# A change to a kernel

A Trainium2 kernel in Tile. Each change is traced through the code before it is run; then its result is given, and at the end why.

## The inputs

From the reference program:

~~~python
D_MODEL = 1024
BATCH = 1
SEQ = 256
DEPTH = 2
GRID_W = 64
CTX_LEN = 256
HEAD_DIM = 64
NA_HEADS = 8
NA_WIN_R = 8
NA_WIN_C = 16
NA_QBLK_C = 16
NA_KBAND_C = 32
FN_GROUPS = 8
FN_GROUP_DIM = 64
WA_HEADS = 8
WA_KV_HEADS = 2
WA_WINDOW = 128
WA_BLOCK = 128
D_FF = 2816
N_BRANCH = 3
N_MOD = 9
ROPE_BASE = 10000.0
EPS = 1e-6
NEG_INF = -1e30
NA_W = NA_HEADS * HEAD_DIM
FN_W = FN_GROUPS * FN_GROUP_DIM
WA_QW = WA_HEADS * HEAD_DIM
WA_KVW = WA_KV_HEADS * HEAD_DIM
BRANCH_W = NA_W
O_NA_K = NA_W
O_NA_V = 2 * NA_W
O_FN = 3 * NA_W
O_WA_Q = O_FN + FN_W
O_WA_K = O_WA_Q + WA_QW
O_WA_V = O_WA_K + WA_KVW
O_GATE = O_WA_V + WA_KVW
P_IN = O_GATE + N_BRANCH * D_MODEL
kernel_name = "hybrid_natten_fnet_swa_prefix_dit"
_drawn_inputs = setup_inputs
def setup_inputs(seed: int = 0) -> dict:
    key = jax.random.key(seed)
    ks = jax.random.split(key, 19)
    D = D_MODEL
    def nrm(k, shape, scale):
        return jax.random.normal(k, shape, jnp.float32) * scale
    return {
        "x": nrm(ks[0], (BATCH, SEQ, D), 1.0),
        "c": nrm(ks[1], (BATCH, D), 1.0),
        "ctx": nrm(ks[2], (BATCH, CTX_LEN, D), 1.0),
        "c_ctx": nrm(ks[3], (D,), 1.0),
        "w_ada": nrm(ks[4], (DEPTH, D, N_MOD * D), D ** -0.5),
        "b_ada": nrm(ks[5], (DEPTH, N_MOD * D), 0.02),
        "g_ffn1": 1.0 + nrm(ks[6], (DEPTH, D), 0.02),
        "ffn1_w13": nrm(ks[7], (DEPTH, D, 2 * D_FF), D ** -0.5),
        "ffn1_w2": nrm(ks[8], (DEPTH, D_FF, D), D_FF ** -0.5),
        "g_mix": 1.0 + nrm(ks[9], (DEPTH, D), 0.02),
        "w_in": nrm(ks[10], (DEPTH, D, P_IN), D ** -0.5),
        "na_bias": nrm(ks[11], (DEPTH, NA_HEADS, 2 * NA_WIN_R - 1, 2 * NA_WIN_C - 1), 0.1),
        "wa_sink": nrm(ks[12], (DEPTH, WA_HEADS), 1.0),
        "w_br": nrm(ks[13], (DEPTH, N_BRANCH, BRANCH_W, D), BRANCH_W ** -0.5),
        "w_out": nrm(ks[14], (DEPTH, D, D), D ** -0.5),
        "g_ffn2": 1.0 + nrm(ks[15], (DEPTH, D), 0.02),
        "ffn2_w13": nrm(ks[16], (DEPTH, D, 2 * D_FF), D ** -0.5),
        "ffn2_w2": nrm(ks[17], (DEPTH, D_FF, D), D_FF ** -0.5),
        "g_final": 1.0 + nrm(ks[18], (D,), 0.02),
    }
def setup_inputs(seed=0):
    import zlib
    import numpy as np
    out = dict(_drawn_inputs(seed))
    spreads = {}
    factors = {'g_ffn1': 4.955,
     'g_mix': 5.431,
     'na_bias': 8.0,
     'wa_sink': 8.0,
     'g_ffn2': 5.591,
     'g_final': 2.904}
    for name, (base, spread) in spreads.items():
        noise = np.random.default_rng([zlib.crc32(name.encode()), seed]).standard_normal(out[name].shape)
        drawn = base * np.exp(spread * noise) if base else spread * noise
        out[name] = jnp.asarray(drawn.astype(out[name].dtype))
    for name, factor in factors.items():
        out[name] = (out[name] * factor).astype(out[name].dtype)
    return out
~~~

## The kernel

This version passes the check below.

~~~python
from contextlib import ExitStack
import numpy as np
import concourse.bass as bass
from concourse import mybir
F32 = mybir.dt.float32
F32R = mybir.dt.float32r
AF = mybir.ActivationFunctionType
ALU = mybir.AluOpType
PSUM = bass.MemoryType.PSUM
D = 1024
KD = D // 128
DEPTH = 2
NLAT = 256
NCTX = 256
NT = NLAT + NCTX
DFF = 2816
KH = DFF // 2 // 128
HD = 64
GRID_W = 64
ROWS = NLAT // GRID_W
WIN_R = 8
WIN_C = 16
WINDOW = 128
O_NA_Q, O_NA_K, O_NA_V, O_FN, O_WA_Q, O_WA_K, O_WA_V, O_GATE = (
    0, 512, 1024, 1536, 2048, 2560, 2688, 2816)
EPS = 1e-6
NEG = -1e30
SUB = 8
N_SUB = 424
N_ACT = 60
TAIL = 3
FOLD = (1, 2, 3)
EARLY_GATES = 6, 12
DUES = [[0.76, 0.237, 2.231, 2.747, 2.824, 1.036, 0.573, 0.572, 1, 7.458],
        [0.8, 0.9, 1.044, 1.349, 1.9, 0.994, 0.21, 0.494, 2, 5.963]]
class Weights:
    def __init__(self, nc, src, raw_p, w_p):
        self.nc, self.src, self.raw_p, self.w_p = nc, src, raw_p, w_p
        self.order, self.pos = [], 0
        self.loaded = self.n_hi = self.n_lo = 0
        self.raw, self.hi, self.lo = {}, {}, {}
        self.on_tile = None
        self.lo_engine = nc.vector
        self.ahead = 1
    def load_to(self, n):
        while self.loaded < min(n, N_SUB):
            t = self.raw_p.tile([128, SUB * 128], F32, tag="raw", name="raw")
            self.nc.sync.dma_start(out=t, in_=self.src[self.loaded])
            self.raw[self.loaded] = t
            self.loaded += 1
    def hi_to(self, n):
        while self.n_hi < min(n, N_SUB):
            i = self.n_hi
            self.load_to(i + 1)
            wh = self.w_p.tile([128, SUB * 128], F32R, tag="w", name="wh")
            self.nc.scalar.activation(out=wh, in_=self.raw[i], func=AF.Copy)
            self.hi[i] = wh
            self.n_hi += 1
    def lo_to(self, n):
        while self.n_lo < min(n, N_SUB):
            i = self.n_lo
            self.hi_to(i + 1)
            wl = self.w_p.tile([128, SUB * 128], F32R, tag="w", name="wl")
            self.lo_engine.tensor_tensor(out=wl, in0=self.raw.pop(i), in1=self.hi[i].bitcast(F32), op=ALU.subtract)
            self.lo[i] = wl
            self.n_lo += 1
    def align(self, n):
        while self.pos % n:
            self.next(None)
    def next(self, key, width=1):
        n, o = divmod(self.pos, SUB)
        assert o + width <= SUB
        if o == 0:
            self.hi.pop(n - 1, None)
            self.lo.pop(n - 1, None)
            self.lo_to(n + 1)
            self.hi_to(n + 1 + self.ahead)
            self.load_to(self.n_lo + 5)
        elif o == SUB // 2:
            self.lo_to(n + 1 + self.ahead)
        if self.on_tile and o % self.tile_step == 2:
            self.on_tile()
        self.order.append((key, width))
        self.pos += width
        s = slice(o * 128, (o + width) * 128)
        return self.hi[n][:, s], self.lo[n][:, s]
class Background:
    def __init__(self, em):
        self.em = em
        self.steps, self.at = [], 0
        self.done = {(0, 0), (0, 1)}
        self.loads, self.tiles, self.n_loaded = [], {}, 0
        for l in range(DEPTH):
            for g in range(9):
                if (l, g) in self.done:
                    continue
                nv = 2 if (l == 0 or g < 5) else 1
                for j in range(KD):
                    self.loads.append((l, g, j))
                    for v in range(nv):
                        self.steps.append((self._sum, (l, g, j, v, len(self.loads) - 1)))
                self.steps.append((self._fin, (l, g, nv)))
    def load_to(self, n):
        em = self.em
        while self.n_loaded < min(n, len(self.loads)):
            t = em.raw_p.tile([128, D], F32, tag="ada", name="ada", bufs=2)
            em.nc.sync.dma_start(out=t, in_=em.d["w_ada"][self.loads[self.n_loaded]])
            self.tiles[self.n_loaded] = t
            self.n_loaded += 1
    def _sum(self, l, g, j, v, i):
        self.load_to(i + 1)
        self.em.ada_sum(self.tiles[i], l, g, j, v)
        if self.steps[self.at][0] != self._sum or self.steps[self.at][1][4] != i:
            self.tiles.pop(i)
            self.load_to(i + 3)
        return True
    def _fin(self, l, g, nv):
        self.em.ada_finish(l, g, slice(0, nv), slice(0, KD))
        self.done.add((l, g))
    def step(self, n):
        while n > 0 and self.at < len(self.steps):
            f, a = self.steps[self.at]
            self.at += 1
            if f(*a):
                n -= 1
    def need(self, l, g):
        while (l, g) not in self.done:
            self.step(1)
class Norm:
    def __init__(self, em, l, g, n, ready=None):
        self.em, self.l, self.g, self.n, self.ready = em, l, g, n, ready
        self.r, self.sums, self.u, self.hn = {}, {}, {}, {}
        self.work, self.at, self.late = {}, 0, lambda: None
        vs = range(n // 256)
        self.order = [(v, k) for v in vs for k in range(KD)]
    def stage1(self, *vs):
        em, nc = self.em, self.em.nc
        ps = em.ps()
        n = 2 * len(vs)
        for i in range(n):
            s = slice(vs[0] * 256 + i * 128, vs[0] * 256 + (i + 1) * 128)
            nc.tensor.matmul(ps[:, i:i + 1], lhsT=em.ssq[:, s], rhs=em.mean, start=True, stop=em.sq7 is None)
            if em.sq7 is not None:
                nc.tensor.matmul(ps[:, i:i + 1], lhsT=em.sq7[:, s], rhs=em.mean, start=False, stop=True)
        t, r = em.small(), em.small()
        nc.vector.tensor_scalar(out=t[:, :n], in0=ps[:, :n], scalar1=EPS, scalar2=None, op0=ALU.add)
        nc.vector.reciprocal(out=r[:, :n], in_=t[:, :n])
        s = em.small()
        nc.scalar.activation(out=s[:, :n], in_=r[:, :n], func=AF.Sqrt)
        for i, v in enumerate(vs):
            self.sums[v] = s[:, 2 * i:2 * i + 2]
    def stage2(self, *vs):
        em = self.em
        ps = em.ps()
        for i, v in enumerate(vs):
            for j in range(2):
                c = slice(i * 256 + j * 128, i * 256 + (j + 1) * 128)
                em.nc.tensor.matmul(ps[:, c], lhsT=self.sums[v][:, j:j + 1].to_broadcast([128, 128]),
                                    rhs=em.ident, start=True, stop=True)
            self.r[v] = ps[:, i * 256:(i + 1) * 256]
    def _step(self, t):
        em, nc = self.em, self.em.nc
        sh, sc = em.mod[self.l, 3 * self.g], em.mod[self.l, 3 * self.g + 1]
        if t < len(self.order):
            v, k = self.order[t]
            s = slice(v * 256, (v + 1) * 256)
            if v == 0:
                self.u[k] = (em.act(), em.act())
            hs = em.tmp()[:, :256]
            nc.vector.scalar_tensor_tensor(out=hs, in0=self.r[v], scalar=sc[:, v, k:k + 1], in1=em.h[k][:, s],
                                           op0=ALU.mult, op1=ALU.mult)
            nc.scalar.activation(out=self.u[k][0][:, s], in_=hs, func=AF.Identity, bias=sh[:, v, k:k + 1])
            self.work[t] = hs
        if 0 <= t - 1 < len(self.order):
            v, k = self.order[t - 1]
            s = slice(v * 256, (v + 1) * 256)
            hi, lo = self.u[k]
            nc.vector.scalar_tensor_tensor(out=lo[:, s], in0=self.work.pop(t - 1), scalar=sh[:, v, k:k + 1],
                                           in1=hi[:, s].bitcast(F32), op0=ALU.add, op1=ALU.subtract)
    def _first(self, k):
        em, nc = self.em, self.em.nc
        hn, u32 = em.tmp(), em.tmp()
        nc.gpsimd.tensor_tensor(out=hn, in0=em.h[k], in1=self.first_r, op=ALU.mult)
        sh, sc = em.mod[self.l, 3 * self.g], em.mod[self.l, 3 * self.g + 1]
        hi, lo = self.u[k] = em.act(), em.act()
        for out in (hi, u32):
            for v in range(2):
                s = slice(v * 256, (v + 1) * 256)
                nc.scalar.activation(out=out[:, s], in_=hn[:, s], func=AF.Identity,
                                     scale=sc[:, v, k:k + 1], bias=sh[:, v, k:k + 1])
        self.late = lambda: (nc.vector if k % 2 else nc.gpsimd).tensor_tensor(
            out=lo, in0=u32, in1=hi.bitcast(F32), op=ALU.subtract)
    def chunks(self, k):
        if self.ready:
            while self.at < min(k + 2, KD):
                late = self.late
                self._first(self.at)
                late()
                self.at += 1
                if self.at + 1 < KD:
                    self.ready(self.at + 1)
            if self.at == KD:
                self.late()
                self.late = lambda: None
            return
        while self.at < min(k + 2, len(self.order) + 1):
            if self.at < len(self.order):
                v, c = self.order[self.at]
                self.em.bg.need(self.l, 3 * self.g + 1)
                if v not in self.r:
                    self.stage1(v)
                    self.stage2(v)
            self._step(self.at)
            self.at += 1
    def all(self):
        return [self.u[k] for k in range(KD)]
class Emit:
    def __init__(self, ctx, tc, d):
        self.tc, self.nc, self.d = tc, tc.nc, d
        pool = lambda name, bufs, **k: ctx.enter_context(tc.tile_pool(name=name, bufs=bufs, **k))
        self.const = pool("const", 1)
        self.act_p = pool("act", N_ACT)
        self.raw_p = pool("raw", 5)
        self.w_p = pool("w", 8)
        self.mod_p = pool("mod", 2)
        self.sm_p = pool("sm", 4)
        self.ps_p = pool("ps", 8, space=PSUM)
        self.W = Weights(self.nc, d["ws"], self.raw_p, self.w_p)
        self.mod = {}
    def ps(self):
        return self.ps_p.tile([128, 512], F32, tag="ps", name="ps")
    def act(self):
        return self.act_p.tile([128, NT], F32R, tag="act", name="act")
    def tmp(self):
        return self.act_p.tile([128, NT], F32, tag="act", name="tmp")
    def small(self, n=4):
        return self.sm_p.tile([128, n], F32, tag="sm", name="sm", bufs=16)
    def mm3(self, ps, w, x, start, stop):
        mm = self.nc.tensor.matmul
        mm(ps, lhsT=w[0], rhs=x[0], start=start, stop=False)
        mm(ps, lhsT=w[0], rhs=x[1], start=False, stop=False)
        mm(ps, lhsT=w[1], rhs=x[0], start=False, stop=stop)
    def split(self, src, dst, scale=None):
        nc = self.nc
        hi, lo = dst
        if scale is None:
            nc.scalar.activation(out=hi, in_=src, func=AF.Copy)
            nc.vector.tensor_tensor(out=lo, in0=src, in1=hi.bitcast(F32), op=ALU.subtract)
        else:
            nc.scalar.activation(out=hi, in_=src, func=AF.Copy, scale=scale)
            nc.vector.scalar_tensor_tensor(out=lo, in0=src, scalar=scale, in1=hi.bitcast(F32),
                                           op0=ALU.mult, op1=ALU.subtract)
    def ada_sum(self, w, l, g, j, v, half=None):
        if (l, g) not in self.mod:
            self.mod[l, g] = self.mod_p.tile([128, 2, KD], F32, tag=f"mod{g}", name=f"mod{g}")
        m = self.mod[l, g][:, v, j:j + 1]
        ks = slice(0, D) if half is None else slice(half * 512, half * 512 + 512)
        self.nc.vector.tensor_tensor_reduce(out=self.dump[:, ks], in0=w, in1=self.silu_row[:, v, ks], scale=1.0,
                                            scalar=m if half else 0.0, op0=ALU.mult, op1=ALU.add, accum_out=m)
    def ada_finish(self, l, g, vs, js, src=None):
        nc = self.nc
        m = self.mod[l, g][:, vs, js]
        b = self.b_ada[:, l, g, js][:, None, :].to_broadcast(list(m.shape))
        nc.vector.tensor_tensor(out=m, in0=m if src is None else src, in1=b, op=ALU.add)
        if g in (1, 4, 7):
            gain = self.gains[:, l, g // 3, js][:, None, :].to_broadcast(list(m.shape))
            nc.vector.scalar_tensor_tensor(out=m, in0=m, scalar=1.0, in1=gain, op0=ALU.add, op1=ALU.mult)
        elif g in (2, 8):
            nc.vector.tensor_scalar(out=m, in0=m, scalar1=0.5, scalar2=None, op0=ALU.mult)
    def first_loads(self, half):
        self.first_w["scale", half] = [self.tmp() for _ in range(KD)]
        for i, t in enumerate(self.first_w["scale", half]):
            self.nc.sync.dma_start(out=t, in_=self.d["w_ada_sc"][half, i])
        yield
        for k in range(half * 4, half * 4 + 4):
            self.first_w[k] = [self.tmp() for _ in range(2)]
            for i, t in enumerate(self.first_w[k]):
                self.nc.sync.dma_start(out=t, in_=self.d["w_ada"][0, 0, k, :, i * 512:i * 512 + 512])
            if k % 2:
                self.W.load_to(min(3, k // 2 + 1))
    def first_scale(self, half):
        nc = self.nc
        ps, row, pt = self.ps(), self.tmp(), self.ps()
        for i, w in enumerate(self.first_w.pop(("scale", half))):
            nc.tensor.matmul(ps[:2, :], lhsT=self.silu_c[:, i, :], rhs=w, start=i == 0, stop=i == KD - 1)
            if i % 2:
                yield
        nc.scalar.activation(out=row[:2, :], in_=ps[:2, :], func=AF.Copy)
        for j in range(4):
            nc.tensor.matmul(pt[:, 2 * j:2 * j + 2], lhsT=row[:2, j * 128:j * 128 + 128], rhs=self.ident[:2, :2],
                             start=True, stop=True)
        if half == 0:
            self.mod[0, 1] = self.mod_p.tile([128, 2, KD], F32, tag="mod1", name="mod1")
        self.ada_finish(0, 1, slice(0, 2), slice(half * 4, half * 4 + 4),
                        pt[:, :8].rearrange("p (j v) -> p v j", v=2))
    def first_shift(self, k):
        for half, w in enumerate(self.first_w.pop(k)):
            for v in range(2):
                self.ada_sum(w, 0, 0, k, v, half)
        self.ada_finish(0, 0, slice(0, 2), slice(k, k + 1))
    def setup(self):
        nc, d = self.nc, self.d
        c = self.const
        cin = c.tile([128, KD, 2], F32, name="cin")
        nc.sync.dma_start(out=cin, in_=d["c"])
        self.silu_c = c.tile([128, KD, 2], F32, name="silu_c")
        nc.scalar.activation(out=self.silu_c, in_=cin, func=AF.Silu)
        self.ident = c.tile([128, 128], F32, name="ident")
        nc.sync.dma_start(out=self.ident, in_=d["ident"])
        rows = [self.tmp() for _ in range(4)]
        for i, t in enumerate(rows):
            nc.sync.dma_start(out=t[:1, :], in_=d["c_row"][i:i + 1])
        self.b_ada = c.tile([128, DEPTH, 9, KD], F32, name="b_ada")
        nc.sync.dma_start(out=self.b_ada, in_=d["b_ada"])
        self.gains = c.tile([128, DEPTH, 3, KD], F32, name="gains")
        nc.sync.dma_start(out=self.gains, in_=d["gains"])
        self.first_w = {}
        loads = self.first_loads(0), self.first_loads(1)
        next(loads[0])
        self.h = [c.tile([128, NT], F32, name=f"h{k}") for k in range(KD)]
        for k in range(KD):
            nc.sync.dma_start(out=self.h[k], in_=d["h"][k])
        for _ in loads[0]:
            pass
        for _ in loads[1]:
            pass
        self.silu_row = c.tile([128, 2, D], F32, name="silu_row")
        self.dump = c.tile([128, D], mybir.dt.bfloat16, name="dump")
        self.bg = Background(self)
        self.mean = c.tile([128, 1], F32, name="mean")
        nc.vector.memset(self.mean, 1.0 / D)
        ones = c.tile([1, 128], F32, name="ones")
        nc.vector.memset(ones, 1.0)
        self.W.lo_engine = nc.gpsimd
        for i, t in enumerate(rows):
            ps = self.ps()
            nc.tensor.matmul(ps, lhsT=ones, rhs=t[:1, :], start=True, stop=True)
            nc.scalar.activation(out=self.silu_row[:, i // 2, i % 2 * 512:i % 2 * 512 + 512], in_=ps, func=AF.Silu)
        scale = self.first_scale(0)
        for _ in range(KD // 2):
            next(scale)
        for k in range(KD):
            self.stat(k, 0, NT, True)
        norm = Norm(self, 0, 0, NT, self.first_shift)
        next(scale, None)
        norm.stage1(0, 1)
        self.first_shift(0)
        self.W.hi_to(1)
        self.W.lo_to(1)
        norm.stage2(0, 1)
        norm.first_r = self.tmp()
        nc.scalar.activation(out=norm.first_r[:, :256], in_=norm.r[0], func=AF.Copy)
        nc.scalar.activation(out=norm.first_r[:, 256:], in_=norm.r[1], func=AF.Copy)
        self.first_shift(1)
        self.g_fin = c.tile([128, KD], F32, name="g_fin")
        self.cos = c.tile([128, NLAT], F32, name="cos")
        self.sin = c.tile([128, NLAT], F32, name="sin")
        self.masks = c.tile([128, 11, NLAT], F32, name="masks")
        nc.gpsimd.memset(self.masks[:, 10, :], 0.0)
        self.sink = c.tile([128, DEPTH, 4, 4], F32, name="sink")
        self.nsink = c.tile([128, DEPTH, 4, 4], F32, name="nsink")
        return norm
    def setup_mix(self):
        nc, d = self.nc, self.d
        nc.sync.dma_start(out=self.g_fin, in_=d["g_final"])
        nc.sync.dma_start(out=self.cos, in_=d["cos"])
        nc.sync.dma_start(out=self.sin, in_=d["sin"])
        nc.sync.dma_start(out=self.masks[:, 8:10, :], in_=d["wa_mask"])
        nc.sync.dma_start(out=self.sink, in_=d["sink"].partition_broadcast(128))
        yield
        nc.gpsimd.tensor_scalar(out=self.nsink, in0=self.sink, scalar1=-1.0, scalar2=None, op0=ALU.mult)
    def mix_loads(self, l):
        self.raw_dft = [self.tmp() for _ in range(2)]
        self.nc.sync.dma_start(out=self.raw_dft[0], in_=self.d["dft_n"])
        self.nc.sync.dma_start(out=self.raw_dft[1][:, :256], in_=self.d["dft_d"])
        self.na_bias_load(l, 0)
        self.na_bias_load(l, 1)
    def stat(self, j, lo, hi, first=False):
        nc = self.nc
        h = self.h[j][:, lo:hi]
        if j == 0:
            self.ssq, self.sq7 = self.tmp(), None
            nc.gpsimd.tensor_tensor(out=self.ssq[:, lo:hi], in0=h, in1=h, op=ALU.mult)
        elif j < KD - 1 or first:
            sq = self.tmp()[:, :hi - lo]
            if first:
                nc.scalar.activation(out=sq, in_=h, func=AF.Square)
            else:
                nc.gpsimd.tensor_tensor(out=sq, in0=h, in1=h, op=ALU.mult)
            add = nc.vector if first else nc.gpsimd
            add.tensor_tensor(out=self.ssq[:, lo:hi], in0=self.ssq[:, lo:hi], in1=sq, op=ALU.add)
        else:
            if self.sq7 is None:
                self.sq7 = self.tmp()
            nc.scalar.activation(out=self.sq7[:, lo:hi], in_=h, func=AF.Square)
    def add_to_h(self, ps, l, g, j, v):
        h = self.h[j][:, v * 256:(v + 1) * 256]
        self.nc.vector.scalar_tensor_tensor(out=h, in0=ps, scalar=self.mod[l, g][:, v, j:j + 1], in1=h,
                                            op0=ALU.mult, op1=ALU.add)
    def project_out(self, tiles, x, l, gate, n, nxt):
        kx = len(x)
        def group(j, lo, hi):
            ps = self.ps()
            for k in range(kx):
                w = self.W.next(tiles(j, k))
                self.mm3(ps[:, :hi - lo], w, (x[k][0][:, lo:hi], x[k][1][:, lo:hi]), k == 0, k == kx - 1)
            for v in range(lo // 256, hi // 256):
                self.add_to_h(ps[:, v * 256 - lo:(v + 1) * 256 - lo], l, gate, j, v)
            if nxt is not None:
                self.stat(j, lo, hi)
        tail = TAIL if nxt is not None and n == NT else 0
        for j in range(KD - tail):
            group(j, 0, n)
        for j in range(KD - tail, KD):
            group(j, 0, NLAT)
        if nxt is None:
            return
        if not tail:
            nxt.stage1(0)
            nxt.stage2(0)
        for i in range(tail):
            group(KD - tail + i, NLAT, NT)
            if i == 0:
                nxt.stage1(0)
            elif i == 1:
                nxt.stage2(0)
                nxt.chunks(3)
    def ffn(self, l, which, n, norm, nxt):
        nc, W = self.nc, self.W
        gate = 2 if which == 1 else 8
        w13, w2 = f"ffn{which}_w13", f"ffn{which}_w2"
        def swish(pa, pb):
            s = self.tmp()
            nc.scalar.activation(out=s[:, :n], in_=pa[:, :n], func=AF.Silu)
            nc.vector.tensor_tensor(out=s[:, :n], in0=s[:, :n], in1=pb[:, :n], op=ALU.mult)
            gh, gl = self.act(), self.act()
            self.split(s[:, :n], (gh[:, :n], gl[:, :n]))
            return gh, gl
        def first(passes):
            pss = [self.ps() for _ in range(4)]
            W.lo_engine = nc.gpsimd if norm.ready else nc.vector
            for vs in passes:
                lo, hi = 256 * vs[0], 256 * (vs[-1] + 1)
                for k in range(KD):
                    norm.chunks(vs[0] * KD + k + (not norm.ready))
                    if norm.ready:
                        if k == 0:
                            scale = self.first_scale(1)
                        for _ in range(2):
                            next(scale, None)
                    if vs == (0,) and n == NT:
                        if k == 2:
                            norm.stage1(1)
                        elif k == 4:
                            norm.stage2(1)
                    x = tuple(t[:, lo:hi] for t in norm.u[k])
                    for q in range(4):
                        w = W.next((w13, l, k * 128, (q % 2) * DFF + (q // 2) * 128))
                        self.mm3(pss[q][:, lo:hi], w, x, k == 0, k == KD - 1)
            W.lo_engine = nc.vector
            W.ahead = 2
            return [swish(pss[0], pss[1]), swish(pss[2], pss[3])]
        for half in range(2):
            g = []
            if half == 0:
                g = first([(0, 1)] if norm.ready else [(0,), (1,)] if n == NT else [(0,)])
                u = norm.all()
                ux = [(a[:, :n], b[:, :n]) for a, b in u]
            self.W.on_tile = lambda: self.bg.step(1)
            self.W.tile_step = 4 if l == 0 else 8
            for i in range(half * KH + len(g), (half + 1) * KH):
                pss = self.ps(), self.ps()
                for ab in range(2):
                    for k in range(KD):
                        w = W.next((w13, l, k * 128, ab * DFF + i * 128))
                        self.mm3(pss[ab][:, :n], w, ux[k], k == 0, k == KD - 1)
                g.append(swish(*pss))
            if half == 0:
                self.bg.need(l, gate)
            if half and which == 1:
                if l == 0:
                    self.mix_setup = self.setup_mix()
                    next(self.mix_setup)
                self.mix_loads(l)
            if half:
                self.W.on_tile = None
            self.project_out(lambda j, k: (w2, l, (half * KH + k) * 128, j * 128), g, l, gate, n,
                             nxt if half else None)
    def project_rows(self, l, u, col, lo, hi, before=None):
        pss = [self.ps() for _ in range(lo, hi, 128)]
        self.W.align(4)
        mm = self.nc.tensor.matmul
        for k in range(KD):
            if before:
                before(k)
            w = self.W.next(("w_in", l, k * 128, col), 4)
            for t, ps in enumerate(pss):
                s = slice(lo + t * 128, lo + (t + 1) * 128)
                mm(ps, lhsT=u[k][0][:, s], rhs=w[0], start=k == 0, stop=False)
                mm(ps, lhsT=u[k][0][:, s], rhs=w[1], start=False, stop=False)
                mm(ps, lhsT=u[k][1][:, s], rhs=w[0], start=False, stop=k == KD - 1)
        return pss
    def split_heads(self, ps):
        out = []
        for a in range(2):
            t = self.act()
            t4 = t.rearrange("p (h s d) -> p h s d", s=2, d=HD)
            src = ps[:, a * 256:(a + 1) * 256].rearrange("p (h d) -> p h d", d=HD)
            self.split(src, (t4[:, :, 0, :], t4[:, :, 1, :]))
            out.append(t)
        return out
    def fourier(self, l, norm, n):
        nc, d = self.nc, self.d
        raw = self.raw_dft
        def lat(k):
            norm.chunks(k)
            if k == 2:
                norm.stage1(1)
            elif k == 4:
                norm.stage2(1)
        def pairs(pss):
            out = []
            for ps in pss:
                t = (self.act(), self.act())
                self.split(ps, t)
                out.append(t)
            return out
        def folded(pss):
            t, a, b = self.tmp(), self.tmp(), self.tmp()
            nc.scalar.activation(out=t, in_=pss[1], func=AF.Copy)
            nc.vector.tensor_tensor(out=a, in0=pss[0], in1=t, op=ALU.add)
            nc.vector.tensor_tensor(out=b, in0=pss[0], in1=t, op=ALU.subtract)
            return a, b
        x = self.project_rows(l, norm.u, O_FN, 0, NLAT, lat)
        norm.chunks(KD + 1)
        parts, x = x, []
        def ctx(k):
            norm.chunks(KD + k)
            if k == 5:
                x.append(folded(parts))
        if n > NLAT:
            parts = self.project_rows(l, norm.u, O_FN, NLAT, n, ctx)
        else:
            norm.chunks(2 * KD)
        yield
        x.append(folded(parts))
        self.W.lo_engine = nc.vector
        yield
        x = [pairs(t) for t in x]
        yield
        dft, = pairs(raw[:1])
        bd = (self.act(), self.act())
        self.split(raw[1][:, :256], (bd[0][:, :256], bd[1][:, :256]))
        yield
        ys, out = [], []
        def along_tokens(fc):
            fs = slice(fc * 128, (fc + 1) * 128)
            pss = []
            for s in range(n // 256):
                ps = self.ps()
                for i, t in enumerate(x[s]):
                    c = slice(i * 256, (i + 1) * 256)
                    self.mm3(ps[:, c], (t[0][:, fs], t[1][:, fs]), (dft[0][:, c], dft[1][:, c]), True, True)
                pss.append(ps)
            ys.append([])
            for ps in pss:
                t = (self.act(), self.act())
                v = "p (c e k) -> p e c k"
                self.split(ps.rearrange("p (e c k) -> p e c k", e=2, c=2),
                           [a.rearrange(v, e=2, c=2) for a in t])
                ys[-1].append(t)
        def along_channels(fc):
            ps = self.ps()
            for s, y in enumerate(ys[fc]):
                for i in range(2):
                    b, c = slice(i * 128, (i + 1) * 128), slice(i * 256, (i + 1) * 256)
                    self.mm3(ps[:, s * 256:(s + 1) * 256], (bd[0][:, b], bd[1][:, b]),
                             (y[0][:, c], y[1][:, c]), i == 0, i == 1)
            ys[fc] = None
            f = self.act()[:, :n], self.act()[:, :n]
            self.split(ps[:, :n].rearrange("p (s e k) -> p s e k", e=2, k=128),
                       [a.rearrange("p (s k e) -> p s e k", e=2, k=128) for a in f])
            out.append(f)
        for fc in range(4):
            along_tokens(fc)
            if fc >= 2:
                along_channels(fc - 2)
        along_channels(2)
        along_channels(3)
        yield out
    def na_bias_load(self, l, p):
        self.nc.sync.dma_start(out=self.masks[:, p % 2 * 4:p % 2 * 4 + 4, :], in_=self.d["na_bias"][l, p])
    def attention(self, makers, fill):
        nc = self.nc
        blocks = []
        def scores(b, i):
            nk, k0 = len(b["kc"]) * 128, b["kc"][0] * 128
            hp, qt = divmod(i, 2)
            qs = slice(b["q0"] + qt * 128, b["q0"] + qt * 128 + 128)
            ps = self.ps()
            q, k, k_lo = b["q"][hp], b["k"][hp], b["k"][2 + hp]
            nc.tensor.matmul(ps[:, :nk], lhsT=q[:, qs], rhs=k[:, k0:k0 + nk], start=True, stop=False)
            nc.tensor.matmul(ps[:, :nk], lhsT=q[:, qs], rhs=k_lo[:, k0:k0 + nk], start=False, stop=True)
            return ps[:, :nk]
        def weights(b, i, ps):
            nk = len(b["kc"]) * 128
            e, nm = self.tmp(), b["nm"][:, i:i + 1]
            m = b["mask"][i]
            two = lambda t: t.rearrange("p (a k) -> p a k", k=NLAT)
            blocks = (self.masks[:, m:m + 1, :] if nk == NLAT else self.masks[:, m:11:10 - m, :])
            nc.vector.tensor_tensor_reduce(out=two(e[:, :nk]), in0=two(ps), in1=blocks, scale=-1.0,
                                           scalar=b["init"][i], op0=ALU.add, op1=ALU.min, accum_out=nm)
            nc.scalar.activation(out=e[:, :nk], in_=e[:, :nk], func=AF.Exp, scale=-1.0, bias=nm,
                                 accum_out=b["sum"][:, i:i + 1])
            if b["sink"] is not None:
                nc.scalar.activation(out=b["es"][:, i:i + 1], in_=b["sink"][:, i:i + 1], func=AF.Exp, bias=nm)
            b["p"].append(e)
        def normalise(b, i0, i1):
            nk = len(b["kc"]) * 128
            r, s = b["r"][:, i0:i1], b["sum"][:, i0:i1]
            if b["sink"] is not None:
                nc.vector.tensor_tensor(out=s, in0=s, in1=b["es"][:, i0:i1], op=ALU.add)
                yield
            nc.vector.reciprocal(out=r, in_=s)
            yield
            for i in range(i0, i1):
                e = b["p"][i][:, :nk]
                nc.vector.tensor_scalar(out=e, in0=e, scalar1=b["r"][:, i:i + 1], scalar2=None, op0=ALU.mult)
        def transposes(b, c):
            ps = self.ps()
            for i in range(4):
                nc.tensor.transpose(ps[:, i * 128:(i + 1) * 128], b["p"][i][:, c * 128:(c + 1) * 128], self.ident)
            t = (self.act(), self.act())
            nc.scalar.activation(out=t[0], in_=ps, func=AF.Copy)
            b["pt"][c] = (t, ps)
        def small_part(b, c):
            t, ps = b["pt"][c]
            nc.vector.tensor_tensor(out=t[1], in0=ps, in1=t[0].bitcast(F32), op=ALU.subtract)
        def values(b, c):
            n = len(b["kc"])
            if c == 0:
                b["ps"] = self.ps(), self.ps()
            t, _ = b["pt"].pop(c)
            for hp in range(2):
                cs = slice(hp * 256, hp * 256 + 256)
                v = b["v"](b["kc"][c], hp)
                for j in range(2):
                    nc.tensor.matmul(b["ps"][hp][:, :256], lhsT=v, rhs=t[j][:, cs],
                                     start=c == 0 and j == 0, stop=c == n - 1 and j == 1)
            if c == n - 1:
                b["t"] = self.tmp()
                for hp in range(2):
                    for j in range(2):
                        nc.scalar.activation(out=b["t"][hp * 64:hp * 64 + 64, j * 256:j * 256 + 256],
                                             in_=b["ps"][hp][j * 64:j * 64 + 64, :256], func=AF.Copy)
        def gather(b):
            add = nc.vector if b is blocks[-1] else nc.gpsimd
            t = b.pop("t")
            add.tensor_tensor(out=b["o"][:, b["q0"]:b["q0"] + 256], in0=t[:, :256], in1=t[:, 256:], op=ALU.add)
            b["left"]()
        def at(g, first, n):
            i, c = divmod(g - first, 4)
            if 0 <= i < len(makers):
                if n is None:
                    n = len(blocks[i]["kc"])
                if c < n:
                    return blocks[i], c
            return None
        for g in range(4 * len(makers) + 8):
            if g % 4 == 0 and g // 4 < len(makers):
                b = makers[g // 4]()
                for name in ("nm", "sum", "es", "r"):
                    b[name] = self.small()
                b["p"], b["pt"] = [], {}
                blocks.append(b)
            x = at(g, 0, 4)
            ps = scores(*x) if x else None
            norms = []
            for i in range(2):
                y = at(g, 3 + 2 * i, 1)
                if y:
                    norms.append(normalise(y[0], 2 * i, 2 * i + 2))
            def more():
                for y in norms:
                    next(y, None)
            more()
            y = at(g, 7, None)
            if y:
                small_part(*y)
            more()
            y = at(g, 6, None)
            if y:
                transposes(*y)
            for i in range(max(0, g // 4 - 4), len(blocks)):
                b = blocks[i]
                if g == 4 * i + 8 + len(b["kc"]) - 1 and "t" in b:
                    gather(b)
            more()
            if x:
                weights(*x, ps)
                if g % 4 == 3 and x[0]["after"]:
                    x[0]["after"]()
            y = at(g, 7, None)
            if y:
                values(*y)
            fill((g + 1) / 4)
        for b in blocks:
            if "t" in b:
                gather(b)
    def mix(self, l, norm, nxt):
        nc, W = self.nc, self.W
        ctxq = l < DEPTH - 1
        n = NT if ctxq else NLAT
        per = n // 256
        fourier = self.fourier(l, norm, n)
        next(fourier)
        u = norm.all()
        if l == 0:
            next(self.mix_setup, None)
        v_na = [self.split_heads(ps) for ps in self.project_rows(
            l, u, O_NA_V, 0, NT, lambda k: next(fourier) if k in FOLD else None)]
        res, pending, later, items, spare, clock = {}, [], [], [], [], [0]
        def project(name, cols, n, evac):
            ps = self.ps()
            for k in range(KD):
                w = W.next(("w_in", l, k * 128, cols))
                self.mm3(ps[:, :n], w, (u[k][0][:, :n], u[k][1][:, :n]), k == 0, k == KD - 1)
                if k == KD - 1:
                    pending.append([evac(name, ps, n), 0])
                yield
        def stack(name, hi, lo, n):
            a, b = self.act(), self.act()
            x, y = slice(0, 64), slice(64, 128)
            if "q" in name[0]:
                moves = (a, x, hi, x), (a, y, lo, x), (b, x, lo, y), (b, y, hi, y)
                res[name] = a, b
            else:
                c, d = self.act(), self.act()
                moves = ((a, x, hi, x), (a, y, hi, x), (b, x, hi, y), (b, y, hi, y),
                         (c, x, lo, x), (c, y, lo, x), (d, x, lo, y), (d, y, lo, y))
                res[name] = a, b, c, d
            for t, i, s, j in moves:
                nc.sync.dma_start(out=t[i, :n].bitcast(F32), in_=s[j, :n].bitcast(F32))
        def plain(scale):
            def evac(name, ps, n):
                hi, lo = self.act(), self.act()
                nc.scalar.activation(out=hi[:, :n], in_=ps[:, :n], func=AF.Copy, scale=scale)
                yield
                nc.vector.scalar_tensor_tensor(out=lo[:, :n], in0=ps[:, :n], scalar=scale,
                                               in1=hi[:, :n].bitcast(F32), op0=ALU.mult, op1=ALU.subtract)
                stack(name, hi, lo, n)
            return evac
        def rope(scale):
            def evac(name, ps, n):
                t, r = self.tmp()[:, :n], self.tmp()[:, :NLAT]
                nc.scalar.activation(out=t, in_=ps[:, :n], func=AF.Copy)
                for b in range(4):
                    o = 32 * (b ^ 1)
                    nc.sync.dma_start(out=r[32 * b:32 * b + 32], in_=t[o:o + 32, :NLAT])
                yield 2
                for x, y, z, op in ((t, t, self.cos, ALU.mult), (r, r, self.sin, ALU.mult), (t, t, r, ALU.add)):
                    nc.gpsimd.tensor_tensor(out=x[:, :NLAT], in0=y[:, :NLAT], in1=z, op=op)
                yield 1
                hi, lo = self.act(), self.act()
                nc.scalar.activation(out=hi[:, :n], in_=t, func=AF.Copy, scale=scale)
                yield
                nc.vector.scalar_tensor_tensor(out=lo[:, :n], in0=t, scalar=scale, in1=hi[:, :n].bitcast(F32),
                                               op0=ALU.mult, op1=ALU.subtract)
                stack(name, hi, lo, n)
            return evac
        def raw(name, ps, n):
            if not spare:
                t = self.tmp()
                spare.extend(t[:, i:i + n] for i in range(0, NT, n))
            t = spare.pop()
            nc.scalar.activation(out=t, in_=ps[:, :n], func=AF.Copy)
            res[name] = t
            yield
        def turn(name, ps, n):
            t = self.tmp()
            nc.scalar.activation(out=t, in_=ps, func=AF.Copy)
            yield
            pt = self.ps()
            for i in range(4):
                nc.tensor.transpose(pt[:, i * 128:(i + 1) * 128], t[:, i * 128:(i + 1) * 128], self.ident)
            yield
            res[name] = self.split_heads(pt)
        def push(due, name, cols, n, evac):
            items.append((due, project(name, cols, n, evac)))
        P = DUES[l]
        for p in range(4):
            due = max(0.0, P[0] * p - P[1])
            push(due, ("nk", p), O_NA_K + 128 * p, NT, plain(1.0))
            push(due, ("nq", p), O_NA_Q + 128 * p, n, plain(0.125))
        push(P[2], "wv", O_WA_V, NT, turn)
        push(P[3], ("wk", 0), O_WA_K, NT, rope(1.0))
        for p in range(4):
            push(P[4] + P[5] * p, ("wq", p), (O_WA_Q + p * 64, O_WA_Q + (p + 4) * 64), n, rope(0.125))
            if p:
                push(P[4] + P[5] * p + P[6], ("gate", p - 1), O_GATE + (p - 1) * D, n, raw)
        n_early = EARLY_GATES[l]
        for i in range(3, n_early):
            push(P[9] + P[7] * (i - 3), ("gate", i), O_GATE + i % 3 * D + i // 3 * 128, n, raw)
        total, points = 0, [(0.0, 0)]
        for due, _ in items:
            total += KD
            if points[-1][0] == due:
                points[-1] = (due, total)
            else:
                points.append((due, total))
        done = [0]
        def pieces(n, force=False):
            for _ in range(n):
                for job in pending + later:
                    if job[1] <= clock[0] or force:
                        break
                else:
                    return
                wait = next(job[0], "end")
                if wait == "end":
                    (pending if job in pending else later).remove(job)
                else:
                    job[1] = clock[0] + (wait or 0)
        def fill(t, n=P[8]):
            k, t = total, t / per
            for (t0, s0), (t1, s1) in zip(points, points[1:]):
                if t <= t1:
                    k = round(s0 + (s1 - s0) * (t - t0) / (t1 - t0))
                    break
            if t <= 0:
                k = points[0][1]
            clock[0] += 1
            pieces(n)
            while done[0] < k:
                if next(items[0][1], 0) == 0:
                    items.pop(0)
                else:
                    done[0] += 1
        def ready(name):
            while name not in res:
                pieces(1, True)
            return res[name]
        o_na, o_wa = [], []
        def split_out(o, p):
            hi, lo = self.act()[:, :n], self.act()[:, :n]
            nc.scalar.activation(out=hi, in_=o[p][:, :n], func=AF.Copy)
            yield
            nc.vector.tensor_tensor(out=lo, in0=o[p][:, :n], in1=hi.bitcast(F32), op=ALU.subtract)
            o[p] = hi, lo
        def left(o, p, lat):
            if o is o_na and (not lat or not ctxq):
                return lambda: later.append([split_out(o, p), 0])
            return lambda: None
        def na_block(p, lat):
            def make():
                if lat:
                    o_na.append(self.tmp())
                return dict(q=ready(("nq", p)), k=ready(("nk", p)), q0=0 if lat else NLAT, o=o_na[p], sink=None,
                            kc=[0, 1, 2, 3] if lat else [2, 3], init=[3e38] * 4, left=left(o_na, p, lat),
                            after=(lambda: self.na_bias_load(l, p + 2)) if lat and p < 2 else None,
                            mask=[p % 2 * 4 + i if lat else 10 for i in range(4)],
                            v=lambda kc, hp: v_na[kc][p // 2][:, (p % 2 * 2 + hp) * 128:(p % 2 * 2 + hp + 1) * 128])
            return make
        def wa_block(p, lat):
            def make():
                if lat:
                    o_wa.append(self.tmp())
                v = ready("wv")
                return dict(q=ready(("wq", p)), k=ready(("wk", 0)), q0=0 if lat else NLAT, o=o_wa[p],
                            sink=self.sink[:, l, p, :], left=left(o_wa, p, lat), kc=[0, 1, 2, 3] if lat else [2, 3], after=None,
                            init=[self.nsink[:, l, p, i:i + 1] for i in range(4)],
                            mask=[8 + i % 2 if lat else 10 for i in range(4)],
                            v=lambda kc, hp: v[kc // 2][:, (kc % 2 * 2 + hp) * 128:(kc % 2 * 2 + hp + 1) * 128])
            return make
        makers = [mk(p, lat) for mk in (na_block, wa_block) for p in range(4) for lat in ([True, False] if ctxq else [True])]
        fill(0.0)
        pieces(4)
        f = next(fourier)
        W.lo_engine = nc.gpsimd
        self.attention(makers, fill)
        W.lo_engine = nc.vector
        while pending or later:
            pieces(1, True)
        early = [ready(("gate", i)) for i in range(n_early)]
        self.merge(l, u, (o_na, f, o_wa), early, n, nxt)
    def merge(self, l, u, branches, early, n, nxt):
        nc, W = self.nc, self.W
        s32, s = [], []
        def split_s(x):
            t = (self.act(), self.act())
            self.split(x[:, :n], (t[0][:, :n], t[1][:, :n]))
            return t[0][:, :n], t[1][:, :n]
        def gates(j):
            sg = []
            for b in range(3):
                if early:
                    t = x = early.pop(0)
                else:
                    t, x = self.tmp(), self.ps()
                    for k in range(KD):
                        w = W.next(("w_in", l, k * 128, O_GATE + b * D + j * 128))
                        self.mm3(x[:, :n], w, (u[k][0][:, :n], u[k][1][:, :n]), k == 0, k == KD - 1)
                nc.scalar.activation(out=t[:, :n], in_=x[:, :n], func=AF.Sigmoid)
                sg.append(t)
            return sg
        parts = branches[0], branches[1], [split_s(x) for x in branches[2]]
        sgs = gates(0)
        for j in range(KD):
            sg = sgs
            if j < KD - 1:
                sgs = gates(j + 1)
            if j == KD - 1:
                s = [split_s(x) for x in s32]
            for b in range(3):
                ps = self.ps()
                for k in range(4):
                    rows = (k * 64, (k + 4) * 64) if b == 2 else k * 128
                    w = W.next((("w_br", b), l, rows, j * 128))
                    self.mm3(ps[:, :n], w, parts[b][k], k == 0, k == 3)
                nc.vector.tensor_tensor(out=sg[b][:, :n], in0=sg[b][:, :n], in1=ps[:, :n], op=ALU.mult)
            t = self.tmp()
            add = nc.gpsimd.tensor_tensor if j < KD - 1 else nc.vector.tensor_tensor
            add(out=t[:, :n], in0=sg[0][:, :n], in1=sg[1][:, :n], op=ALU.add)
            add(out=t[:, :n], in0=t[:, :n], in1=sg[2][:, :n], op=ALU.add)
            s32.append(t)
        s.append(split_s(s32[-1]))
        self.bg.need(l, 5)
        self.project_out(lambda j, k: ("w_out", l, k * 128, j * 128), s, l, 5, n, nxt)
    def finish(self, norm, out):
        nc = self.nc
        for k in range(KD):
            t = self.tmp()
            nc.vector.scalar_tensor_tensor(out=t[:, :NLAT], in0=self.h[k][:, :NLAT], scalar=self.g_fin[:, k:k + 1],
                                           in1=norm.r[0], op0=ALU.mult, op1=ALU.mult)
            nc.sync.dma_start(out=out[k], in_=t[:, :NLAT])
def emit(tc, d, out):
    with ExitStack() as ctx:
        e = Emit(ctx, tc, d)
        ctx.enter_context(tc.manual_schedule())
        norm = e.setup()
        for l in range(DEPTH):
            n = NT if l < DEPTH - 1 else NLAT
            mixed, last, nxt = Norm(e, l, 1, NT), Norm(e, l, 2, n), Norm(e, l + 1, 0, n)
            e.ffn(l, 1, NT, norm, mixed)
            e.mix(l, mixed, last)
            e.ffn(l, 2, n, last, nxt)
            norm = nxt
        e.finish(norm, out)
        assert -(-e.W.pos // SUB) == N_SUB, e.W.pos / SUB
    return e.W.order
def constants():
    f = np.float32
    t = np.arange(NLAT)
    nf = HD // 4
    inv = (f(10000.0) ** (-np.arange(nf, dtype=f) / f(nf))).astype(f)
    ang = np.concatenate([(t // GRID_W).astype(f)[:, None] * inv, (t % GRID_W).astype(f)[:, None] * inv], -1)
    cos, sin = np.cos(ang).T, np.sin(ang).T
    band = np.where(np.abs(t[:, None] - t[None]) <= WINDOW, 0.0, NEG).astype(f).reshape(2, 128, NLAT)
    ang_n = 2 * np.pi * (np.outer(t, t) % NLAT) / NLAT
    ang_n = ang_n[:NLAT // 2]
    dft_n = np.concatenate([wave(ang_n[:, i::2]) for i in range(2) for wave in (np.cos, np.sin)], -1)
    e = np.arange(HD)
    ang_d = 2 * np.pi * (np.outer(e, e) % HD) / HD
    eye = np.eye(2)
    dft_d = np.concatenate([np.kron(eye, np.cos(ang_d)), -np.kron(eye, np.sin(ang_d))], -1) / 128.0
    return {
        "ident": np.eye(128, dtype=f),
        "cos": np.concatenate([cos] * 4, 0),
        "sin": np.concatenate([-sin, sin] * 2, 0),
        "wa_mask": band.transpose(1, 0, 2),
        "dft_n": dft_n,
        "dft_d": dft_d,
    }
def pack(inputs, order):
    w = {k: np.asarray(v) for k, v in inputs.items()}
    a = {k: np.ascontiguousarray(v, dtype=np.float32) for k, v in constants().items()}
    fm = lambda t: t.reshape(t.shape[:-1] + (t.shape[-1] // 128, 128))
    h = np.concatenate([w["x"][0], w["ctx"][0]], 0)
    a["h"] = h.T.reshape(KD, 128, NT)
    a["c"] = fm(np.stack([w["c"][0], w["c_ctx"]])).transpose(2, 1, 0)
    a["c_row"] = np.stack([w["c"][0], w["c_ctx"]]).reshape(4, 512)
    a["b_ada"] = w["b_ada"].reshape(DEPTH, 9, KD, 128).transpose(3, 0, 1, 2)
    a["gains"] = fm(np.stack([w["g_ffn1"], w["g_mix"], w["g_ffn2"]], 1)).transpose(3, 0, 1, 2)
    a["g_final"] = fm(w["g_final"]).T
    a["w_ada"] = w["w_ada"].reshape(DEPTH, D, 9, KD, 128).transpose(0, 2, 3, 4, 1)
    a["w_ada_sc"] = w["w_ada"][0, :, D:2 * D].reshape(KD, 128, 2, 512).transpose(2, 0, 1, 3)
    c, t = np.arange(GRID_W), np.arange(NLAT)
    start = np.clip(c - WIN_C // 2, 0, GRID_W - WIN_C)
    inside = (c[None] >= start[:, None]) & (c[None] < start[:, None] + WIN_C)
    row, col = t // GRID_W, t % GRID_W
    dr = row[None] - row[:, None] + WIN_R - 1
    dc = np.clip(col[None] - col[:, None], 1 - WIN_C, WIN_C - 1) + WIN_C - 1
    b = np.full((DEPTH, 8, NLAT, NLAT), NEG, np.float32)
    inside = np.tile(inside, (ROWS, ROWS))
    b[:, :, inside] = w["na_bias"][:, :, dr[inside], dc[inside]]
    a["na_bias"] = b.reshape(DEPTH, 4, 2, 2, 128, NLAT).transpose(0, 1, 4, 2, 3, 5).reshape(DEPTH, 4, 128, 4, NLAT)
    s = w["wa_sink"]
    a["sink"] = np.stack([s[:, :4], s[:, :4], s[:, 4:], s[:, 4:]], -1)
    ws = np.zeros((N_SUB, 128, SUB * 128), np.float32)
    pos = 0
    def idx(i, n):
        if isinstance(i, tuple):
            return np.concatenate([np.arange(j, j + 64) for j in i])
        return np.arange(i, i + n)
    for key, width in order:
        if key is None:
            pos += 1
            continue
        name, l, r, c = key
        src = w[name[0]][l, name[1]] if isinstance(name, tuple) else w[name][l]
        n, o = divmod(pos, SUB)
        if not isinstance(r, tuple):
            src = src[r:r + 128]
        else:
            src = src[idx(r, 128)]
        src = src[:, idx(c, 0)] if isinstance(c, tuple) else src[:, c:c + 128 * width]
        ws[n, :, o * 128:(o + width) * 128] = src
        pos += width
    a["ws"] = ws
    return {k: np.ascontiguousarray(v) for k, v in a.items()}
SHAPES = {
    "ws": (N_SUB, 128, SUB * 128), "w_ada": (DEPTH, 9, KD, 128, D), "w_ada_sc": (2, KD, 128, 512), "c_row": (4, 512), "h": (KD, 128, NT),
    "c": (128, KD, 2), "b_ada": (128, DEPTH, 9, KD), "gains": (128, DEPTH, 3, 8), "g_final": (128, 8),
    "na_bias": (DEPTH, 4, 128, 4, NLAT), "sink": (DEPTH, 4, 4), "ident": (128, 128),
    "cos": (128, NLAT), "sin": (128, NLAT), "wa_mask": (128, 2, NLAT),
    "dft_n": (128, 2 * NLAT), "dft_d": (128, 256),
}
def kernel(**inputs):
    import concourse.bacc as bacc
    import concourse.tile as tile
    from concourse.bass_utils import run_bass_kernel_spmd
    nc = bacc.Bacc("TRN2", target_bir_lowering=False, num_devices=1, dynamic_dma_scratch_size=1024)
    d = {k: nc.dram_tensor(f"in_{k}", s, F32, kind="ExternalInput").ap() for k, s in SHAPES.items()}
    out = nc.dram_tensor("out_y", (KD, 128, NLAT), F32, kind="ExternalOutput").ap()
    with tile.TileContext(nc) as tc:
        order = emit(tc, d, out)
    arrays = {f"in_{k}": v for k, v in pack(inputs, order).items()}
    r = run_bass_kernel_spmd(nc, [arrays], core_ids=[0])
    y = r.results[0]["out_y"]
    return np.ascontiguousarray(y.reshape(D, NLAT).T).reshape(1, NLAT, D)
~~~

## The check

Each version is built for the chip and then run in the instruction-level simulator with its race detector on. The run must end, and the outputs must be finite and agree with the reference within bounds. A version can fail by a data race, a semaphore race, a deadlock, NaN or inf, wrong values, a read of memory that it has not written, or a refusal by the build. The simulator fills memory that was never written with NaN and refuses most reads of bytes that still belong to an earlier tile. Tile gives a tile its slot at its first write; tiles of one tag take their slots in the order in which the code first writes them, while other ready work may be reordered; a deadlock over slots is found when the kernel is built.

## Change 1, to the kernel above

~~~diff
--- before.py
+++ after.py
@@ -61,7 +61,12 @@
             i = self.n_lo
             self.hi_to(i + 1)
             wl = self.w_p.tile([128, SUB * 128], F32R, tag="w", name="wl")
-            self.lo_engine.tensor_tensor(out=wl, in0=self.raw.pop(i), in1=self.hi[i].bitcast(F32), op=ALU.subtract)
+            raw, n = self.raw.pop(i), SUB * 128
+            step = n if self.lo_engine is self.nc.vector else n // 2
+            for o in range(0, n, step):
+                s = slice(o, o + step)
+                self.lo_engine.tensor_tensor(out=wl[:, s], in0=raw[:, s], in1=self.hi[i][:, s].bitcast(F32), op=ALU.subtract)
+            del raw
             self.lo[i] = wl
             self.n_lo += 1
     def align(self, n):
~~~

### Trace

1. The diff has one hunk, in `Weights.lo_to`. The single `tensor_tensor` subtract that writes `wl` (pool `w_p`, tag "w", shape [128, 1024], F32R) from `raw` (pool `raw_p`, tag "raw", F32) and `self.hi[i]` (tag "w") becomes a loop over column slices. `step` is 1024 when `self.lo_engine is self.nc.vector`, and 512 otherwise. `raw` is popped into a local and deleted after the loop. No PSUM bank, explicit semaphore, pool size or tile shape is touched.

2. Loop by hand, with `n = SUB * 128 = 1024`. For step 1024, `range(0, 1024, 1024)` gives o = 0 and slice 0:1024, which matches the old instruction. For step 512 it gives o = 0 and o = 512, slices 0:512 and 512:1024, that is bytes 0–2047 and 2048–4095 of each partition. The two slices are disjoint and cover all 1024 columns. The highest index is 1023, inside all three tiles.

3. Does `n, = SUB * 128` shadow the parameter? It does: `raw, n = self.raw.pop(i), SUB * 128` rebinds `n`, the argument of `lo_to(self, n)`, and the loop condition is `while self.n_lo < min(n, N_SUB)`. After the first trip `n` is 1024, so the bound becomes min(1024, 424) = 424. Step 2 holds for each trip, but the number of trips changes.

4. First call. `setup` sets `self.W.lo_engine = nc.gpsimd`, then calls `self.W.hi_to(1)` and `self.W.lo_to(1)`. Trip i = 0: 0 < 1, `hi_to(1)` does nothing, `wl` for sub 0 is written in two halves, `n_lo` = 1, `n` = 1024. Before the change the loop ended here. Now 1 < 424 and it continues. Trip i = 1: `hi_to(2)` creates `wh` for sub 1 from `raw[1]`, then `wl` 1. The loop runs to i = 423, emitting every load, every `wh` copy and every `wl` subtract inside `setup`, before any weight matmul.

5. Python-level state. `hi_to(i + 1)` calls `load_to(i + 1)`, so `self.raw[i]` exists at each pop. `self.hi[i]` exists too. Later calls in `next` find `n_lo`, `n_hi` and `loaded` at 424 and do nothing; `self.hi[n]` and `self.lo[n]` are all present. `pos` advances as before, so the final assert on `N_SUB` holds. No exception arises while tracing.

6. Slots of tag "w": `self.w_p = pool("w", 8)`, 8 slots. The first writes come in code order: wh0, wl0, wh1, wl1, wh2, wl2, wh3, wl3 take all 8. wh4 needs a release of an earlier tile. wh0 and wl0 are read by the matmuls of `first` in `ffn(0, 1)`, `self.mm3(pss[q][:, lo:hi], w, x, ...)`, for k = 0 and 1 (8 positions per sub, 4 per k). So wh4 waits on TensorE matmuls written later in the code.

7. What do those matmuls need? Their moving operand is `norm.u[k]`, written in `_first`: `nc.gpsimd.tensor_tensor(out=hn, ...)`, ScalarE activations into `hi` and `u32`, and the late subtract. `hn` reads `norm.first_r`, written by two ScalarE copies that the code places after `lo_to(1)`. On ScalarE the copy into wh4 (`nc.scalar.activation(out=wh, ...)`) now stands ahead of all of these in code order. On GpSimd the subtracts for wl4 to wl423 stand ahead of `hn`.

8. Does the order bind? `emit` enters `tc.manual_schedule()`; its definition is not printed. The kernel interleaves its instructions by hand throughout (`pieces`, `fill`, `on_tile`). With code order kept, the cycle is: wh4 copy (ScalarE) waits for a "w" slot; the slot waits for the k = 0, 1 matmuls; these wait for `u[0]` hi; that activation sits behind the wh4 copy on ScalarE. The cycle is closed.

9. If other ready work were moved past the blocked copies, the weights would proceed sub by sub in consumption order, since `next` reads subs 0, 1, 2 in sequence. The raw loads hold 5 "raw" slots and "ada" has its own tag. In that case the values stay correct, with all subtracts on GpSimd; operands are SBUF only, legal for that engine, and both halves use the same partitions, so no cross-core read appears. This escape depends on reordering that the manual schedule is set up to exclude.

10. Remaining places. The sync queue has the same blockage: raw loads past the fifth free slot precede the "ada" loads of `Background`. `del raw` drops only a local name. Space is unchanged, as no pool or tile shape changed. The halves read only bytes written by the DMA and the `wh` copy, so there is no unwritten read.

11. Weighing. The slicing itself is sound (steps 2, 9, 10). The rebinding of `n` makes the first `lo_to(1)` emit 848 tiles of tag "w" against 8 slots ahead of their consumers and of the producers of those consumers' inputs. The ninth tile, wh4, cannot get a slot in program order. The forecast is a deadlock over slots, found at build; a pass needs the scheduler to reorder around it.

Verdict before the run: it deadlocks (chance of passing: 7 in 100).

### Result

The version deadlocked.

~~~text
DeadlockException: Deadlock detected!
Tile wh_283 (needed by I-284, InstActivation from kernel.py::56) is waiting for a slot of tag 'w' of pool 'w' (bufs=8); all of that tag's slots are held by wh_259, wh_264, wh_269, wh_276, wl_261, wl_266, wl_271, wl_278.
Tile raw_316 (needed by I-317, InstDMACopy from kernel.py::48) is waiting for a slot of tag 'raw' (without tag= or offset=, a tile's tag is its name) of pool 'raw' (bufs=5); all of that tag's slots are held by raw_281, raw_288, raw_295, raw_302, raw_309.
If the tiles on a line above must be live at the same time, raise bufs= for their tag or give some of them another tag.
  line 1040, in kernel: with tile.TileContext(nc) as tc:
~~~

## Trying a fix

Steps 3, 4 and 6 of the trace found this fault: `raw, n = self.raw.pop(i), SUB * 128` rebinds the bound of `lo_to`. The message's `wh_283` is the ninth tile of tag "w", behind the eight holders `wh_259` to `wl_278`; `raw_316` waits likewise for a sixth "raw" slot. The width needs its own name.

~~~diff
--- before.py
+++ after.py
@@ -62,7 +62,7 @@
             self.hi_to(i + 1)
             wl = self.w_p.tile([128, SUB * 128], F32R, tag="w", name="wl")
-            raw, n = self.raw.pop(i), SUB * 128
-            step = n if self.lo_engine is self.nc.vector else n // 2
-            for o in range(0, n, step):
+            raw, cols = self.raw.pop(i), SUB * 128
+            step = cols if self.lo_engine is self.nc.vector else cols // 2
+            for o in range(0, cols, step):
                 s = slice(o, o + step)
                 self.lo_engine.tensor_tensor(out=wl[:, s], in0=raw[:, s], in1=self.hi[i][:, s].bitcast(F32), op=ALU.subtract)
~~~

With the width under the name `cols`, `n` stays the argument, so `lo_to(1)` emits one subtract pair and returns, and tiles of tags "w" and "raw" are made at the same points as in the passing kernel. What remains new is two half-width GpSimd subtracts per tile: disjoint columns, full coverage, same partitions, no extra slot. Each matmul depends on the writer of the half it reads. The small remaining risk is an order or semaphore effect of the added instructions. Chance of passing: 95 in 100.

The patched version passed the check.

The run confirms that giving the width its own name is enough. It passed with the two halves in place. They arise only while `lo_engine` is `nc.gpsimd`, so "two half-width GpSimd subtracts per tile" was too wide: a subtract on `nc.vector` stays one instruction. The patched version was not run on a chip. The patch cures the fault: it restores the bound instead of hiding the wait, and keeps the whole change, so nothing is given up. The printed code shows no other place to mend.

## Why change 1 failed

The rule, from the code and the message: a slot of a tag returns only after its tile's readers finish, so with code order kept, tiles must not outrun `bufs` before those readers can run. In the passing kernel the argument stayed 1, so `setup` held two "w" tiles. The build did not move the blocked readers' inputs ahead.

On a chip. The build stops while the instructions are being ordered, so no program exists and nothing reaches a chip.

The trace in hindsight. Steps 3, 6 and 7 decide the case and hold. Step 11 is false in "emit 848 tiles": wh0 came from the earlier `self.W.hi_to(1)`, so `lo_to(1)` would emit 423 + 424 = 847. Step 4's "every load, every `wh` copy" errs likewise, since raw 0 to 2 were loaded in `first_loads`. Step 8 rested on the unprinted `tc.manual_schedule()`, and step 9's "set up to exclude" was a guess; the result settles that no reordering freed a slot. The message confirms step 10's wait on "raw", but does not show the "ada" loads behind it. That wait follows from the same fault and is gone in the patched version.

To carry over. When a change adds a local name inside a loop that allocates pool tiles, compare it with the function's parameters and the loop condition. Then recount the trips of the first call, and compare with `bufs` the number of tiles of the tag whose last reader is not yet emitted. The first reader is not enough: each `wh` is read by its own subtract at once, yet keeps its slot for the matmuls.
